# A change to a kernel

A Trainium2 kernel in raw Bass. Each change is traced through the code before it is run; then its result is given, and at the end why.

## The inputs

From the reference program:

~~~python
D_MODEL = 1024
BATCH = 1
SEQ = 512
DEPTH = 1
NORM_EPS = 1e-6
DA_HEADS = 8
DA_HEAD_DIM = 64
DA_QK_DIM = DA_HEADS * 2 * DA_HEAD_DIM
DA_V_DIM = DA_HEADS * 2 * DA_HEAD_DIM
ROPE_THETA = 10000.0
Q_BLOCK = 128
GD_HEADS = 8
GD_HEAD_K = 128
GD_HEAD_V = 128
GD_QK_DIM = GD_HEADS * GD_HEAD_K
GD_V_DIM = GD_HEADS * GD_HEAD_V
CONV_WIDTH = 4
CHUNK = 64
IN_SPLITS = (DA_QK_DIM, DA_QK_DIM, DA_V_DIM, GD_QK_DIM, GD_QK_DIM, GD_V_DIM, GD_V_DIM, GD_HEADS, GD_HEADS, D_MODEL, D_MODEL)
IN_DIM = 2 * DA_QK_DIM + DA_V_DIM + 2 * GD_QK_DIM + 2 * GD_V_DIM + 2 * GD_HEADS + 2 * D_MODEL
N_EXPERTS = 32
TOP_K = 4
D_EXPERT = 1024
SWIGLU_ALPHA = 1.702
SWIGLU_LIMIT = 7.0
EXPERT_BLOCK = 128
kernel_name = 'hybrid_diffattn_gdn_moe_block'
_drawn_inputs = setup_inputs
def setup_inputs(seed: int = 0) -> dict:
    key = jax.random.key(seed)
    ks = jax.random.split(key, 24)
    f32 = jnp.float32
    L = DEPTH
    def normal(k, shape, scale):
        return jax.random.normal(k, shape, f32) * scale
    def gain(k, shape):
        return 1.0 + 0.02 * jax.random.normal(k, shape, f32)
    dt = jnp.exp(jax.random.uniform(ks[10], (L, GD_HEADS), f32, math.log(1e-3), math.log(1e-1)))
    return {
        'x': normal(ks[0], (BATCH, SEQ, D_MODEL), 1.0),
        'mix_norm_g': gain(ks[1], (L, D_MODEL)),
        'w_in': normal(ks[2], (L, D_MODEL, IN_DIM), D_MODEL ** -0.5),
        'da_lambda_q1': normal(ks[3], (L, DA_HEAD_DIM), 0.1),
        'da_lambda_k1': normal(ks[4], (L, DA_HEAD_DIM), 0.1),
        'da_lambda_q2': normal(ks[5], (L, DA_HEAD_DIM), 0.1),
        'da_lambda_k2': normal(ks[6], (L, DA_HEAD_DIM), 0.1),
        'da_subln_g': gain(ks[7], (L, 2 * DA_HEAD_DIM)),
        'gd_conv_w': normal(ks[8], (L, CONV_WIDTH, 2 * GD_QK_DIM + GD_V_DIM), CONV_WIDTH ** -0.5),
        'gd_a_log': jnp.log(jax.random.uniform(ks[9], (L, GD_HEADS), f32, 1.0, 16.0)),
        'gd_dt_bias': dt + jnp.log(-jnp.expm1(-dt)),
        'gd_norm_g': gain(ks[11], (L, GD_HEAD_V)),
        'w_out': normal(ks[12], (L, D_MODEL, D_MODEL), D_MODEL ** -0.5),
        'ffn_norm_g': gain(ks[13], (L, D_MODEL)),
        'router_w': normal(ks[14], (L, D_MODEL, N_EXPERTS), D_MODEL ** -0.5),
        'router_b': normal(ks[15], (L, N_EXPERTS), 0.01),
        'exp_w_gate': normal(ks[16], (L, N_EXPERTS, D_MODEL, D_EXPERT), D_MODEL ** -0.5),
        'exp_b_gate': normal(ks[17], (L, N_EXPERTS, D_EXPERT), 0.01),
        'exp_w_up': normal(ks[18], (L, N_EXPERTS, D_MODEL, D_EXPERT), D_MODEL ** -0.5),
        'exp_b_up': normal(ks[19], (L, N_EXPERTS, D_EXPERT), 0.01),
        'exp_w_down': normal(ks[20], (L, N_EXPERTS, D_EXPERT, D_MODEL), D_EXPERT ** -0.5),
        'exp_b_down': normal(ks[21], (L, N_EXPERTS, D_MODEL), 0.01),
        'final_norm_g': gain(ks[22], (D_MODEL,)),
    }
def setup_inputs(seed=0):
    import zlib
    import numpy as np
    out = dict(_drawn_inputs(seed))
    spreads = {}
    factors = {'da_lambda_q2': 20.804,
     'router_b': 3.057,
     'exp_b_gate': 8.0,
     'exp_b_up': 8.0,
     'exp_b_down': 8.0,
     'final_norm_g': 7.965}
    for name, (base, spread) in spreads.items():
        noise = np.random.default_rng([zlib.crc32(name.encode()), seed]).standard_normal(out[name].shape)
        drawn = base * np.exp(spread * noise) if base else spread * noise
        out[name] = jnp.asarray(drawn.astype(out[name].dtype))
    for name, factor in factors.items():
        out[name] = (out[name] * factor).astype(out[name].dtype)
    return out
~~~

## The kernel

This version passes the check below. Parts that the changes do not touch are left out, as marked.

~~~python
import math
from contextlib import ExitStack
import numpy as np
import concourse.bass as bass
from concourse import mybir
F32 = mybir.dt.float32
F32R = mybir.dt.float32r
BF16 = mybir.dt.bfloat16
I32 = mybir.dt.int32
U32 = mybir.dt.uint32
ALU = mybir.AluOpType
ACT = mybir.ActivationFunctionType
AX = mybir.AxisListType
P = 128
D = 1024
SEQ = 512
NT = SEQ // P
KC = D // P
# ... lines 19 to 24 left out
NE, TOPK = 32, 4
# ... lines 26 to 51 left out
        self.sem, self.known, self.count, self.marks = sem, known, 0, {}
    def next(self, key=None, by=1):
        self.count += by
        self.marks[key] = self.count
        return self.sem, by
    def at(self, key):
        return self.sem, self.known.get(key, 1)
    def last(self):
        return self.sem, self.count
def layer_kernel(nc, io, known):
    signals = {}
    with ExitStack() as ctx:
# ... lines 64 to 69 left out
        h2_dram = nc.dram_tensor("h2_rows", [SEQ, D], F32, kind="Internal").ap()
# ... lines 71 to 74 left out
        tokid = sb("tokid", [P, NT * TOPK], I32)
        arena_at = -(-nc.sbuf_base // 32) * 32
        arena = sb("arena", [P, 46 * 1024])
        def place(name, word, shape, dt=F32):
            return nc.alloc_sbuf_tensor_at(name, shape, dt, offset=arena_at + 4 * word)
        K = 1024
# ... lines 81 to 83 left out
        xs = place("xs", 40 * K, [P, NT, D])
# ... lines 85 to 87 left out
        h2T = place("h2T", 24 * K, [P, KC, SEQ])
        scratch = place("scratch", 28 * K, [P, 18 * K])
        raw_w = [place(f"raw_w{r}", w * K, [P, 2 * K]) for r, w in enumerate((24, 26, 44))]
        wba_hi = place("wba_hi", 44 * K - 256, [P, KC, 2 * H], F32R)
        wba_lo = place("wba_lo", 44 * K - 128, [P, KC, 2 * H], F32R)
        CHUNK = 2048
# ... lines 94 to 100 stand in the diff
        gate_s = [sb(f"gate{k}", [P, QUART]) for k in range(2)]
        small = sb("small", [P, 1024])
        def C(name):
            a, b = CST[name]
            return cst[:, a:b]
        def G(name):
            a, b = PAR[name]
            return par[:, a:b]
        small_at = [0]
        def sm(width):
            a = small_at[0]
            small_at[0] += width
            assert small_at[0] <= 1024
            return small[:, a:a + width]
        ident = C("ident")
# ... lines 116 to 126 left out
        h2 = ob[:, :, :]
        def at_k(k, n=K):
            a = round((k - 28) * K)
            return scratch[:, a:a + n]
# ... lines 131 to 148 left out
        wdiff = [at_k(38 + k / 2, HALF) for k in range(2)]
        wT = [at_k(39 + k / 2, HALF) for k in range(2)]
        sqm = [at_k(36 + k) for k in range(2)]
# ... lines 152 to 171 stand in the diff
        ba = sm(NT * 2 * H).rearrange("p (t c) -> p t c", t=NT)
        beta, gdec, spt, spe = (sm(NT * H).rearrange("p (t h) -> p t h", t=NT) for _ in range(4))
        ealog = sm(H)
# ... lines 175 to 177 left out
        k_s, v_s, k_w, o_q, o_s = (sm(NT * H).rearrange("p (t h) -> p t h", t=NT) for _ in range(5))
        lam2, nlam = sm(2), sm(1)
        mx, nmx, esum, recs, ratio = sm(4), sm(4), sm(4), sm(4), sm(2)
# ... lines 181 to 187 stand in the diff
        lamtmp = sm(DH)
        ld_cst, ld_x, ld_ba, ld_bias, ld_rt, ld_x2, ld_g = (signal(n) for n in (
            "ld_cst", "ld_x", "ld_ba", "ld_bias", "ld_rt", "ld_x2", "ld_g"))
        ld_w = [signal(f"ld_w{s}") for s in range(3)]
        w_hi_done, w_lo_done, w_lo_pool = signal("w_hi_done"), signal("w_lo_done"), signal("w_lo_pool")
        pe_hT, pe_proj, pe_gd, pe_att, pe_mrg, pe_rt = (signal(n) for n in (
            "pe_hT", "pe_proj", "pe_gd", "pe_att", "pe_mrg", "pe_rt"))
        act_pre, act_conv, act_gd, act_att, act_mrg, act_rt = (signal(n) for n in (
            "act_pre", "act_conv", "act_gd", "act_att", "act_mrg", "act_rt"))
        dve_pre, dve_conv, dve_gd, dve_att, dve_mrg, dve_rt, dve_fin = (signal(n) for n in (
            "dve_pre", "dve_conv", "dve_gd", "dve_att", "dve_mrg", "dve_rt", "dve_fin"))
        pool_pre, pool_gd, pool_att, pool_mrg = (signal(n) for n in ("pool_pre", "pool_gd", "pool_att", "pool_mrg"))
        st_h2, st_rt, st_y, st_out, act_fin = (signal(n) for n in ("st_h2", "st_rt", "st_y", "st_out", "act_fin"))
        ld_row = [signal(f"ld_row{s}") for s in range(6)]
        x_rows, x_idx = signal("x_rows"), signal("x_idx")
        e_tr = signal("e_tr")
        ld_e = [signal(f"ld_e{r}") for r in range(6)]
        e_used, a_hi, v_lo, p_lo = signal("e_used"), signal("a_hi"), signal("v_lo"), signal("p_lo")
# ... lines 206 to 209 left out
        DA, GATE, OUT = 12, 24, 36
# ... lines 211 to 214 left out
        def w_done(s):
            return (w_lo_pool if by_pool(s) else w_lo_done).at(s)
        def w_split(e, s, small):
            if small:
                e.wait_ge(*w_hi_done.at(s))
                e.tensor_tensor(w_lo[s % 2][:, :], raw_w[s % 3][:, :], w_hi[s % 2][:, :], ALU.subtract).then_inc(*(w_lo_pool if by_pool(s) else w_lo_done).next(s))
            else:
# ... lines 222 to 224 left out
                e.activation(w_hi[s % 2][:, :], raw_w[s % 3][:, :], ACT.Copy).then_inc(*w_hi_done.next(s))
# ... lines 226 to 230 left out
        def chunk_source(e, c):
            if c < 8:
                w, hf, rows = io["w_up" if c // 2 % 2 else "w_gate"], c // 4, D // 2
                return w[bass.ds(e, 1), c % 2 * rows:(c % 2 + 1) * rows, hf * HALF:(hf + 1) * HALF].rearrange("e (c p) n -> p (e c) n", p=P)
            rows = D // 4
# ... lines 236 to 245 stand in the diff
            sp.dma_start(cst[:, :], io["cst"]).then_inc(ld_cst.sem, 16)
            sp.dma_start(par[:, :], io["par"]).then_inc(ld_cst.sem, 16)
            sp.dma_start(tokid[:, :], io["tokid"]).then_inc(ld_cst.sem, 16)
            for s, (name, c0) in enumerate(columns):
                if s >= 3:
                    sp.wait_ge(*w_done(s - 3))
                if s == DA + 2:
                    sp.wait_ge(*dve_gd.at("end"))
                    sp.wait_ge(*pool_gd.at("end"))
                sp.dma_start(by_rows(raw_w[s % 3][:, :]), io[name][:, c0:c0 + QUART].rearrange("(c p) n -> p c n", p=P)).then_inc(ld_w[s % 3].sem, 16)
                if s == 1:
                    sp.dma_start(wba[:, :, :], io["w_in"][:, C_BA:C_BA + 2 * H].rearrange("(c p) n -> p c n", p=P)).then_inc(ld_ba.sem, 16)
# ... lines 258 to 263 stand in the diff
                for c in range(12):
                    if c >= 6 or not isinstance(i, int):
# ... lines 266 to 272 stand in the diff
            with sp.If(n_extra > 0):
                with sp.Fori(NE, NBLK) as i:
                    e = sp.value_load(be[0:1, bass.ds(i - NE, 1)], min_val=0, max_val=NE - 1)
                    load_block(e, i)
            for t in range(NT):
                sp.wait_ge(*dve_fin.at(("out", t)))
                sp.dma_start(io["out"].rearrange("(t p) c -> p t c", p=P)[:, t, :], xs[:, t, :]).then_inc(st_out.sem, 16)
            sp.wait_ge(st_out.sem, 16 * NT)
        @block.gpsimd
        def _(g):
            def nxt(key=None):
                return pool_pre.next(key)
            g.memset(e_idx[:, :], 0).then_inc(*nxt())
            g.wait_ge(*pool_pre.last())
            g.dma_start(rowtok_dram.rearrange("(p b) o -> p (b o)", p=P), e_idx[:, :]).then_inc(st_rt.sem, 16)
            for r in range(2):
                g.memset(raw[r][:, 0:3], 0.0).then_inc(*nxt("pad"))
            for j, name in enumerate(("b_gate", "b_up", "b_down")):
                for part in range(3):
                    g.dma_start(bias_st[j][32 * part:32 * part + NE, :], io[name]).then_inc(ld_bias.sem, 16)
            g.wait_ge(ld_cst.sem, 48)
            g.tensor_copy(sel[:, :], C("onehot")[0:96, :]).then_inc(*nxt("bias"))
# ... lines 295 to 299 left out
            def gdn_pool(t):
                for gr in range(2):
                    hs = slice(4 * gr, 4 * gr + 4)
                    g.wait_ge(*act_gd.at(("dT", t, gr)))
                    g.tensor_tensor(dT[:, hs, :], dT[:, hs, :], over_heads(C("upper"), 4), ALU.mult).then_inc(*pool_gd.next(("dT", t, gr)))
# ... lines 305 to 311 left out
                if t > 0:
                    for gr in range(2):
# ... lines 314 to 316 left out
                        g.tensor_tensor(ob[:, t, cs], ob[:, t, cs], qs_s[:, hs, :].rearrange("p h n -> p (h n)"), ALU.add).then_inc(*pool_gd.next(("o", t, gr)))
# ... lines 318 to 320 left out
            g.memset(e_idx1, 0).then_inc(*pool_gd.next("end"))
# ... lines 322 to 325 left out
            for c in range(4):
                for t in range(NT):
# ... lines 328 to 331 left out
                    g.tensor_tensor(roped[c % 2][:, t, :], rope1[k % 2], rope2[k % 2], ALU.add).then_inc(*pool_att.next(("rope", c, t)))
            g.wait_ge(*pool_att.last())
            g.memset(e_idx1, 0).then_inc(*pool_att.next("end"))
            for s in range(GATE + 2, OUT + 2):
                w_split(g, s, True)
                for t in {GATE + 10: (0, 1), GATE + 11: (2, 3)}.get(s, ()):
                    g.wait_ge(*act_att.at(("gate", 8 * NT - 1)))
# ... lines 339 to 344 stand in the diff
            for k in range(NT * TOPK):
                g.indirect_dma_start(out=rowtok_dram[:, :], out_offset=bass.IndirectOffsetOnAxis(ap=scat[:, k:k + 1], axis=0),
                                     in_=tokid[:, k:k + 1], in_offset=None).then_inc(st_rt.sem, 16)
# ... lines 348 to 371 stand in the diff
            with g.If(n_extra > 0):
                with g.Fori(NE, NBLK) as i:
                    body(i)
                g.wait_ge(x_rows.sem, 16 * (NBLK + 1))
                g.wait_ge(st_y.sem, 16 * (NBLK + 1))
            g.wait_ge(x_rows.sem, 16 * (NE + 1))
            g.wait_ge(st_y.sem, 16 * (NE + 1))
            def collect(rows):
                for k in range(NT * TOPK):
# ... lines 381 to 383 left out
                    g.indirect_dma_start(out=ring[:, r, 0:D], out_offset=None, in_=rows,
                                         in_offset=bass.IndirectOffsetOnAxis(ap=y_idx[:, k:k + 1], axis=0)).then_inc(ld_row[r].sem, 16)
# ... lines 386 to 390 left out
        def _(a):
            a.wait_ge(ld_x.sem, 16)
            for t in range(NT):
                a.activation(xn[:, t, :], x0[:, t, :], ACT.Square, accum_out=ss[:, t:t + 1]).then_inc(*act_pre.next(("ss", t)))
# ... lines 395 to 397 left out
            for kc in range(KC):
                a.wait_ge(*pe_hT.at(kc))
                a.activation(hT_hi[:, kc, :], ps[kc][:, :], ACT.Copy, scale=G("mix_g")[:, kc:kc + 1]).then_inc(*act_pre.next(("hT", kc)))
# ... lines 401 to 404 left out
            a.activation(wba_hi[:, :, :], wba[:, :, :], ACT.Copy).then_inc(*act_pre.next("wba"))
# ... lines 406 to 408 left out
            def strength_and_decay():
                a.wait_ge(*dve_gd.at("ba"))
                a.activation(beta, ba[:, :, 0:H], ACT.Sigmoid).then_inc(*act_gd.next("beta"))
                a.activation(ealog, G("a_log"), ACT.Exp).then_inc(*act_gd.next())
# ... lines 413 to 478 left out
            for c in range(6):
                for t in range(NT):
                    if c >= 4:
                        a.wait_ge(*pe_proj.at(("da", c, t)))
                        a.activation(va[:, t, (c - 4) * HALF:(c - 3) * HALF], ps[t][:, :], ACT.Copy).then_inc(*act_att.next(("v", c - 4, t)))
                    if t % 2 == 1:
                        w_split(a, DA + 2 * c + 2 + t // 2, False)
                if 1 <= c < 5:
                    for h4 in range(4):
                        a.wait_ge(*pe_att.at(("qkT", c - 1, h4)))
                        dst = (qaT if c < 3 else kaT)[:, 4 * ((c - 1) % 2) + h4, :]
                        a.activation(dst, ps[4 + h4][:, :], ACT.Copy).then_inc(*act_att.next(("qkT", c - 1, h4)))
            def att_wT(n):
                h, i = divmod(n, NT)
                a.wait_ge(*pe_att.at(("wT", n)))
                a.activation(wT[n % 2][:, 0:(i + 1) * P], ps[4][:, 0:(i + 1) * P], ACT.Copy).then_inc(*act_att.next(("wT", n)))
            def att_out(n):
# ... lines 496 to 503 left out
                a.activation(qaT[:, h, i * P:(i + 1) * P], ps[5][:, 0:P], ACT.Copy, scale=rec).then_inc(*act_att.next(("out", n)))
# ... lines 505 to 533 left out
            a.activation(oasq, oasq, ACT.Sqrt).then_inc(*act_mrg.next("ostd"))
            for kc in range(KC):
                a.wait_ge(*pe_mrg.at(("mT", kc)))
# ... lines 537 to 542 stand in the diff
                    a.wait_ge(*act_rt.at(("ss", t - 1)))
                a.activation(junk, xs[:, t, :], ACT.Square, accum_out=ss[:, t:t + 1]).then_inc(*act_rt.next(("ss", t)))
                a.wait_ge(*dve_rt.at(("var", t)))
# ... lines 546 to 567 stand in the diff
                a.activation(ys[:, HALF:D], ps[5][:, :], ACT.Copy).then_inc(a_y.sem, 1)
# ... lines 569 to 579 stand in the diff
                to_hi(avT_hi, 0, 6, 4 * i + 3)
                w_parts(i, range(10, 11))
                a.wait_ge(v_act.sem, 8 * i + 13)
                a.activation(sg[1], gm[1], ACT.Sigmoid, scale=ALPHA).then_inc(a_sig.sem, 1)
                to_hi(xT_hi, 0, 7, 4 * i + 4)
                w_parts(i, range(11, 12))
                to_hi(xT_hi, 1, 6, 4 * i + 5)
# ... lines 587 to 593 stand in the diff
            n_extra = a.value_load(be[0:1, 15:16], min_val=0, max_val=EXTRA)
            with a.If(n_extra > 0):
                with a.Fori(NE, NBLK) as i:
                    body(i)
                    result(i)
            for t in range(NT):
# ... lines 600 to 606 stand in the diff
        @block.tensor
        def _(pe):
            pe.sem_inc(e_used.sem, 4)
# ... lines 610 to 619 left out
            def by_channel(ct):
                s, cols = ct // 2, slice(ct % 2 * P, (ct % 2 + 1) * P)
                pe.wait_ge(*w_done(s))
# ... lines 623 to 638 left out
            pe.wait_ge(*dve_pre.at(("hT", KC - 1)))
# ... lines 640 to 800 left out
            def gate_rows(k):
                for q in range(GATE_ROWS * k, GATE_ROWS * (k + 1)):
                    u, kc = divmod(q, KC)
                    g, t = divmod(u, NT)
                    if kc == 0:
                        if t == 0:
                            pe.wait_ge(*w_done(GATE + g))
# ... lines 808 to 828 left out
            pe.wait_ge(*act_att.at("end"))
# ... lines 830 to 837 left out
            for s in (OUT, OUT + 1):
                pe.wait_ge(*w_done(s))
            for kc in range(KC):
# ... lines 841 to 843 left out
                for part in range(2):
                    for t in range(NT):
                        mm = by_token(ps[t][:, part * QUART:(part + 1) * QUART], mT_hi, mT_lo, t, OUT + part, kc, part == 0, part == 1)
# ... lines 847 to 852 stand in the diff
                pe.wait_ge(*dve_mrg.at(("x1", 0, t)))
                for part in range(2):
# ... lines 855 to 890 stand in the diff
            pe.wait_ge(*pool_pre.at("bias"))
            def bias(b, e, col):
# ... lines 893 to 898 left out
            def body(i, e):
                def act_T(hf):
                    pe.wait_ge(v_act.sem, 8 * i + 4 * hf + 12)
                    if hf:
                        pe.wait_ge(v_tr.sem, 4 * i + 4)
                    for j in range(4):
                        mm = pe.transpose(ps[6 + hf][:, j * P:(j + 1) * P], av[hf][:, j * P:(j + 1) * P], ident)
                    mm.then_inc(e_tr.sem, 1)
                pe.wait_ge(v_tr.sem, 4 * i + 2)
                for s in range(4):
                    pe.wait_ge(v_act.sem, 8 * i + 4 * (s // 2) + s % 2 + 1)
                    bias(s, e, s % 2 * D + s // 2 * HALF)
                    for c in (2 * s, 2 * s + 1):
                        pe.wait_ge(*small_part(i, c))
                        for j in range(4):
                            mm = in_parts(s, xT_hi, xT_lo, 4 * (c % 2) + j, c, j * HALF, c % 2 == 1 and j == 3)
                        mm.then_inc(e_used.sem, 1)
                        if c == 6:
                            act_T(0)
                pe.wait_ge(x_rows.sem, 16 * i + 32)
                rows_T(7, 0)
                pe.wait_ge(v_y.sem, i + 1)
                pe.wait_ge(a_y.sem, i + 1)
                for nh in range(2):
                    bias(4 + nh, e, 2 * D + nh * HALF)
                pe.wait_ge(v_tr.sem, 4 * i + 3)
                for c in range(8, 12):
                    pe.wait_ge(*small_part(i, c))
                    if c == 9:
                        rows_T(6, 1)
                    if c == 10:
                        pe.wait_ge(v_tr.sem, 4 * i + 6)
                    for j in range(2):
                        for nh in range(2):
                            mm = in_parts(4 + nh, avT_hi, avT_lo, 2 * (c - 8) + j, c, j * D + nh * HALF, c == 11 and j == 1)
# ... lines 934 to 940 stand in the diff
                with pe.Fori(NE, NBLK) as i:
                    e = pe.value_load(be[0:1, bass.ds(i - NE, 1)], min_val=0, max_val=NE - 1)
                    body(i, e)
        @block.vector
        def _(v):
            v.sem_inc(v_act.sem, 8)
            v.sem_inc(v_y.sem, 1)
            def then(sig, ins, key=None):
                ins.then_inc(*sig.next(key))
                v.wait_ge(*sig.last())
# ... lines 951 to 957 left out
            for kc in range(KC):
                v.wait_ge(*act_pre.at(("hT", kc)))
                v.scalar_tensor_tensor(out=hT_lo[:, kc, :], in0=ps[kc][:, :], scalar=G("mix_g")[:, kc:kc + 1], in1=hT_hi[:, kc, :],
                                       op0=ALU.mult, op1=ALU.subtract).then_inc(*dve_pre.next(("hT", kc)))
# ... lines 962 to 965 left out
            v.tensor_tensor(wba_lo[:, :, :], wba[:, :, :], wba_hi[:, :, :], ALU.subtract).then_inc(*dve_pre.next("wba"))
# ... lines 967 to 1095 left out
                            then(dve_gd, v.tensor_copy(state[:, hs, :], bank4(4 + gr)), ("S", t, gr))
# ... lines 1097 to 1149 left out
            v.wait_ge(*pool_att.at("end"))
# ... lines 1151 to 1183 left out
            def merged_lo(kc):
                v.wait_ge(*act_mrg.at(("mT", kc)))
                v.tensor_tensor(mT_lo[:, kc, :], ps[4 + kc % 4][:, :], mT_hi[:, kc, :], ALU.subtract).then_inc(*dve_mrg.next(("mT", kc)))
# ... lines 1187 to 1194 left out
                if h:
                    merged_lo(h - 1)
            merged_lo(H - 1)
# ... lines 1198 to 1204 stand in the diff
                    xc = xs[:, t, c * HALF:(c + 1) * HALF]
                    v.tensor_tensor(xc, xc, ps[t][:, :], ALU.add).then_inc(*dve_mrg.next(("x1", c, t)))
                    if c == 0:
                        continue
                    v.wait_ge(*act_rt.at(("ss", t)))
                    sst, rst = ss[:, t:t + 1], rstd[:, t:t + 1]
                    then(dve_rt, v.tensor_scalar(sst, sst, 1.0 / D, EPS, ALU.mult, ALU.add), ("var", t))
                    v.wait_ge(*act_rt.at(("std", t)))
# ... lines 1213 to 1242 stand in the diff
            then(dve_rt, v.tensor_tensor_scan(inc, C("ones")[:, 0:NE], xb, 0.0, ALU.mult, ALU.add))
            then(dve_rt, v.tensor_tensor(shift, inc, xb, ALU.subtract))
            then(dve_rt, v.scalar_tensor_tensor(out=shift, in0=shift, scalar=float(P), in1=C("base"), op0=ALU.mult, op1=ALU.subtract))
            then(dve_rt, v.tensor_scalar(shift, shift, float(P * (NE - 1)), None, ALU.add))
            big = rt_at("big").rearrange("p (b e) -> p b e", e=NE)
            then(dve_rt, v.tensor_tensor(big, over_cols(C("iota")[:, 0:16], NE), inc.unsqueeze(1).to_broadcast([P, 16, NE]), ALU.is_ge))
            bef = rt_at("bef")
            then(dve_rt, v.tensor_reduce(bef, big, AX.X, ALU.add))
# ... lines 1251 to 1258 stand in the diff
            then(dve_rt, v.tensor_tensor(dest, dest, C("base").unsqueeze(1).to_broadcast([P, NT, NE]), ALU.add))
            hot4, dk = rt_at("hot").rearrange("p (t k e) -> p t k e", t=NT, k=TOPK), rt_at("dk")
            then(dve_rt, v.tensor_tensor(hot4, hot4, dest.unsqueeze(2).to_broadcast([P, NT, TOPK, NE]), ALU.mult))
            then(dve_rt, v.tensor_reduce(dk, hot, AX.X, ALU.add))
            then(dve_rt, v.tensor_copy(y_idx, dk))
            blk, blkf = rt_at("blk").bitcast(I32), rt_at("blkf")
# ... lines 1265 to 1270 left out
            def to_lo(dst, hi, k, bank, value):
                v.wait_ge(a_tr.sem, value)
                cols = slice(k * HALF, (k + 1) * HALF)
                v.tensor_tensor(dst[:, cols], ps[bank][:, :], hi[:, cols], ALU.subtract).then_inc(v_tr.sem, 1)
            for half in range(2):
# ... lines 1276 to 1282 stand in the diff
            def swiglu(i, hf):
                n = 8 * i + 4 * hf + 8
                v.wait_ge(e_used.sem, 12 * i + 4 * hf + 6)
                v.wait_ge(v_act.sem, n)
                v.tensor_scalar(gm[hf], ps[2 * hf][:, :], LIMIT, None, ALU.min).then_inc(v_act.sem, 1)
                v.wait_ge(e_used.sem, 12 * i + 4 * hf + 8)
                v.tensor_scalar(um[hf], ps[2 * hf + 1][:, :], LIMIT, -LIMIT, ALU.min, ALU.max).then_inc(v_act.sem, 1)
                v.wait_ge(v_act.sem, n + 2)
                v.scalar_tensor_tensor(out=um[hf], in0=um[hf], scalar=1.0, in1=gm[hf], op0=ALU.add, op1=ALU.mult).then_inc(v_act.sem, 1)
# ... lines 1292 to 1295 left out
            def result(i):
                v.wait_ge(e_used.sem, 12 * i + 16)
                v.wait_ge(st_y.sem, 16 * i + 16)
                v.tensor_copy(ys[:, 0:HALF], ps[4][:, :]).then_inc(v_y.sem, 1)
            def body(i, before=False):
                w_parts(i, range(0, 3))
                if before:
                    result(i - 1)
                w_parts(i, range(3, 8))
                swiglu(i, 0)
                w_parts(i, range(8, 10))
                to_lo(avT_lo, avT_hi, 0, 6, 4 * i + 3)
                w_parts(i, range(10, 11))
                swiglu(i, 1)
                to_lo(xT_lo, xT_hi, 0, 7, 4 * i + 4)
                to_lo(xT_lo, xT_hi, 1, 6, 4 * i + 5)
                w_parts(i, range(11, 12))
                to_lo(avT_lo, avT_hi, 1, 7, 4 * i + 6)
# ... lines 1314 to 1364 left out
def kernel(**inputs):
# ... lines 1366 to 1370 left out
    cst, tok = constants()
    conv = x["gd_conv_w"][0].reshape(4, 24, P).transpose(2, 1, 0).reshape(P, 96)
    par = np.concatenate([x["mix_norm_g"].reshape(KC, P).T, conv, rows(x["gd_a_log"]), rows(x["gd_dt_bias"]), rows(x["router_b"]),
# ... lines 1374 to 1380 stand in the diff
        nc = bacc.Bacc("TRN2", target_bir_lowering=False, num_devices=1)
        io = {name: nc.dram_tensor(f"in_{name}", a.shape, mybir.dt.from_np(a.dtype), kind="ExternalInput").ap()
              for name, a in arrays.items()}
        io["out"] = nc.dram_tensor("out_rows", (SEQ, D), F32, kind="ExternalOutput").ap()
# ... lines 1385 to 1389 left out
~~~

## The check

Each version is built for the chip and then run in the instruction-level simulator with its race detector on. The run must end, and the outputs must be finite and agree with the reference within bounds. A version can fail by a data race, a semaphore race, a deadlock, NaN or inf, wrong values, a read of memory that it has not written, or a refusal by the build. The simulator fills memory that was never written with NaN and refuses most reads of bytes that still belong to an earlier tile. The race detector takes semaphore waits and drains, with what follows from them, as order. Queue order serves between TensorE's matmuls and transposes, except in the row-tile case below; on another engine it does not order a compute instruction's write after an earlier compute instruction's read, whatever the distance. It also counts as data races, when nothing orders them, two engines on one PSUM bank and 32-partition quadrant, reads included; two matmuls from different row tiles of one tiling mode into one bank and quadrant; and two Pool instructions in which different Q7 cores both read or both write the same 16 partitions, the cores being counted from each operand's start partition. A wait on an engine's compute instruction covers its earlier compute instructions. Most reads of SBUF or PSUM bytes last written under another tensor's name are refused, padding included.

## Change 1, to the kernel above

~~~diff
--- before.py
+++ after.py
@@ -94,7 +94,7 @@
         w_hi = [place(f"w_hi{i}", w * K, [P, CHUNK], F32R) for i, w in enumerate((28, 32, 12, 16))]
         w_lo = [place(f"w_lo{i}", w * K, [P, CHUNK], F32R) for i, w in enumerate((30, 34, 14, 18))]
         xT_hi, xT_lo, avT_hi, avT_lo = (place(n, w * K, [P, D], F32R) for n, w in (
-            ("xT_hi", 45), ("xT_lo", 20), ("avT_hi", 21), ("avT_lo", 22)))
+            ("xT_hi", 39), ("xT_lo", 20), ("avT_hi", 21), ("avT_lo", 22)))
         btab = sb("btab", [96, 3 * D], BF16)
         sel = sb("sel", [96, NE], BF16)
         wba = sb("wba", [P, KC, 2 * H])
@@ -152,20 +152,22 @@
         ga = at_k(40, 4 * K).rearrange("p (t c) -> p t c", t=NT)
         gf, g2, junk = at_k(36), at_k(37), at_k(39)
         rw = at_k(38, KC * NE).rearrange("p (c e) -> p c e", c=KC)
-        rt = place("rt", 12 * K, [P, 4 * K])
+        rank_row = at_k(38.25, P)
+        rt = place("rt", 44 * K, [P, 2 * K])
         rt_cols, n = {}, 0
         for name, w in dict(scat=16, lg=128, top=32, tix=32, tixf=16, hot=512, mask=128, gsum=4, cnt=32, xb=32, inc=32, shift=32,
-                            big=512, bef=16, rank=128, dest=128, dk=16, blk=16, blkf=16).items():
+                            big=512, bef=16, rank=128, dest=128, dk=16, blk=16, blkf=16, tokf=16).items():
             rt_cols[name] = (n, n + w)
             n += w
-        assert n <= 4 * K
+        assert n <= 2 * K
         def rt_at(name):
             lo, hi = rt_cols[name]
             return rt[:, lo:hi]
-        xg = at_k(44)
+        xg = at_k(37)
         gm, sg, um, av = ([raw_ap[:, k * HALF:(k + 1) * HALF] for k in range(2)] for raw_ap in
                           (place(n, w * K, [P, D]) for n, w in (("gm", 24), ("sg", 25), ("um", 26), ("av", 27))))
         ys = place("ys", 23 * K, [P, D])
+        junk_fin = place("junk_fin", 26 * K, [P, D])
         banks = ctx.enter_context(nc.psum_tensor("banks", [P, 8, HALF], F32))
         ps = [banks[:, b, :] for b in range(8)]
         ss, rstd = sm(NT), sm(NT)
@@ -181,7 +183,7 @@
         osq, oasq = sm(NT * H), sm(NT * H)
         e_idx = sm(RT_W).bitcast(I32)
         e_idx1 = sm(1).bitcast(I32)
-        e_held = sm(1).bitcast(I32)
+        e_held, e_idx0 = sm(1).bitcast(I32), sm(1).bitcast(I32)
         y_idx = sm(NT * TOPK).bitcast(I32)
         gw = sm(NT * TOPK)
         be = sm(16).bitcast(I32)
@@ -236,10 +238,11 @@
             return io["w_down"][bass.ds(e, 1), (c - 8) * rows:(c - 7) * rows, :].rearrange("e (c p) n -> p (e c) n", p=P)
         def raw_chunk(c):
             return ring[:, c % 6, :]
-        ON_POOL = (1, 5, 9)
+        def on_pool(i):
+            return (0, 1, 2) if isinstance(i, int) and i == 0 else (1, 5, 9)
         def small_part(i, c):
-            mine = [k for k in range(12) if (k in ON_POOL) == (c in ON_POOL)]
-            return (p_lo if c in ON_POOL else v_lo).sem, len(mine) * i + mine.index(c) + 1
+            mine = [k for k in range(12) if (k in on_pool(i)) == (c in on_pool(i))]
+            return (p_lo if c in on_pool(i) else v_lo).sem, len(mine) * i + mine.index(c) + 1
         @block.sync
         def _(sp):
             sp.dma_start(x0[:, :, :], io["x"].rearrange("(t p) c -> p t c", p=P)).then_inc(ld_x.sem, 16)
@@ -258,6 +261,7 @@
             sp.wait_ge(*dve_mrg.at(("m", H - 1)))
             sp.dma_start(xs[:, :, :], io["x"].rearrange("(t p) c -> p t c", p=P)).then_inc(ld_x2.sem, 16)
             sp.dma_start(g2, io["ffn_g"].to_broadcast([P, D])).then_inc(ld_g.sem, 16)
+            sp.dma_start(rank_row, io["rank_row"].to_broadcast([P, P])).then_inc(ld_g.sem, 16)
             sp.dma_start(rw, io["router_w"].rearrange("(c p) e -> p c e", p=P)).then_inc(ld_g.sem, 16)
             sp.dma_start(gf, io["final_g"].to_broadcast([P, D])).then_inc(ld_g.sem, 16)
             def load_block(e, i):
@@ -266,7 +270,8 @@
                         sp.wait_ge(*(small_part(i, c - 6) if c >= 6 else small_part(i - 1, c + 6)))
                     sp.dma_start(raw_chunk(c).rearrange("p (c n) -> p c n", n=HALF if c < 8 else D), chunk_source(e, c)).then_inc(ld_e[c % 6].sem, 16)
             load_block(0, 0)
-            with sp.Fori(1, NE) as i:
+            load_block(1, 1)
+            with sp.Fori(2, NE) as i:
                 load_block(i, i)
             sp.wait_ge(*dve_rt.at("be"))
             n_extra = sp.value_load(be[0:1, 15:16], min_val=0, max_val=EXTRA)
@@ -339,6 +344,16 @@
                     g.tensor_scalar(ga[:, t, :], ga[:, t, :], 1.0, None, ALU.add).then_inc(*pool_mrg.next())
                     g.wait_ge(*pool_mrg.last())
                     g.tensor_tensor(heads(ga[:, t, :]), heads(ga[:, t, :]), over_heads(G("subln"), H), ALU.mult).then_inc(*pool_mrg.next(("ga", t)))
+            def w_part(i, c):
+                g.wait_ge(a_hi.sem, 12 * i + c + 1)
+                g.tensor_tensor(w_lo[c % 4][:, :], raw_chunk(c), w_hi[c % 4][:, :], ALU.subtract).then_inc(p_lo.sem, 1)
+            w_part(0, 0)
+            w_part(0, 1)
+            g.wait_ge(st_h2.sem, 16 * NT)
+            g.wait_ge(*dve_rt.at("idx0"))
+            g.indirect_dma_start(out=xg, out_offset=None, in_=h2_dram[:, :],
+                                 in_offset=bass.IndirectOffsetOnAxis(ap=e_idx0, axis=0)).then_inc(x_rows.sem, 16)
+            w_part(0, 2)
             g.wait_ge(st_rt.sem, 16)
             g.wait_ge(*dve_rt.at("dest"))
             scat = rt_at("scat").bitcast(I32)
@@ -348,24 +363,22 @@
             g.wait_ge(st_rt.sem, 16 * (NT * TOPK + 1))
             g.dma_start(e_idx[:, :], rowtok_dram.rearrange("(p b) o -> p (b o)", p=P)).then_inc(ld_rt.sem, 16)
             g.wait_ge(ld_rt.sem, 16)
-            g.wait_ge(st_h2.sem, 16 * NT)
-            g.wait_ge(*dve_rt.at("end"))
-            def gather(i, first=False):
-                g.tensor_copy(e_idx1, e_idx[:, bass.ds(i, 1)] if not first else e_idx[:, 0:1]).then_inc(x_idx.sem, 1)
-                g.wait_ge(x_idx.sem, 2 * i + 1)
+            def gather(i):
+                g.tensor_copy(e_idx1, e_idx[:, bass.ds(i, 1)]).then_inc(x_idx.sem, 1)
+                g.wait_ge(x_idx.sem, 2 * i - 1)
                 g.tensor_tensor(e_held, e_idx1, e_idx1, ALU.add).then_inc(x_idx.sem, 1)
                 g.indirect_dma_start(out=xg, out_offset=None, in_=h2_dram[:, :],
                                      in_offset=bass.IndirectOffsetOnAxis(ap=e_idx1, axis=0)).then_inc(x_rows.sem, 16)
-            gather(0, True)
-            def body(i):
+            def body(i, first=False):
                 g.wait_ge(e_tr.sem, 4 * i + 2)
                 g.wait_ge(x_rows.sem, 16 * i + 16)
-                g.wait_ge(x_idx.sem, 2 * i + 2)
+                if not first:
+                    g.wait_ge(x_idx.sem, 2 * i)
                 gather(i + 1)
-                for c in ON_POOL:
-                    g.wait_ge(a_hi.sem, 12 * i + c + 1)
-                    g.tensor_tensor(w_lo[c % 4][:, :], raw_chunk(c), w_hi[c % 4][:, :], ALU.subtract).then_inc(p_lo.sem, 1)
-            body(0)
+                if not first:
+                    for c in on_pool(i):
+                        w_part(i, c)
+            body(0, True)
             with g.Fori(1, NE) as i:
                 body(i)
             n_extra = g.value_load(be[0:1, 15:16], min_val=0, max_val=EXTRA)
@@ -537,6 +550,11 @@
                 a.activation(mT_hi[:, kc, :], ps[4 + kc % 4][:, :], ACT.Copy).then_inc(*act_mrg.next(("mT", kc)))
             for s in (OUT + 2, OUT + 3):
                 w_split(a, s, False)
+            def h2_out(t):
+                for half in range(2):
+                    a.wait_ge(*pe_rt.at(("h2T", t, half)))
+                    a.activation(h2T[:, 4 * half:4 * half + 4, t * P:(t + 1) * P], ps[4 + 2 * (t % 2) + half].rearrange("p (c n) -> p c n", c=4),
+                                 ACT.Copy).then_inc(*act_rt.next(("h2T", t, half)))
             for t in range(NT):
                 a.wait_ge(*dve_mrg.at(("x1", 1, t)))
                 if t:
@@ -546,22 +564,23 @@
                 a.activation(rstd[:, t:t + 1], ss[:, t:t + 1], ACT.Sqrt).then_inc(*act_rt.next(("std", t)))
                 a.wait_ge(*dve_rt.at(("h2", t)))
                 a.dma_start(h2_dram[t * P:(t + 1) * P, :], h2[:, t, :]).then_inc(st_h2.sem, 16)
-            for kc in range(KC):
-                a.wait_ge(*pe_rt.at(("h2T", kc)))
-                a.activation(h2T[:, kc, :], ps[4 + kc % 4][:, :], ACT.Copy).then_inc(*act_rt.next(("h2T", kc)))
+                if 0 < t:
+                    h2_out(t - 1)
+            def w_parts(i, chunks):
+                for c in chunks:
+                    a.wait_ge(ld_e[c % 6].sem, 32 * i + 16 * (c // 6) + 16)
+                    a.wait_ge(e_used.sem, 12 * i + c + 1)
+                    a.activation(w_hi[c % 4][:, :], raw_chunk(c), ACT.Copy).then_inc(a_hi.sem, 1)
+            w_parts(0, range(0, 1))
+            h2_out(NT - 1)
+            w_parts(0, range(1, 4))
             a.wait_ge(*dve_rt.at("gsub"))
             a.activation(gw, gw, ACT.Exp).then_inc(*act_rt.next("gexp"))
-            a.wait_ge(*dve_rt.at("end"))
             def to_hi(dst, k, bank, value):
                 a.wait_ge(e_tr.sem, value)
                 a.activation(dst[:, k * HALF:(k + 1) * HALF], ps[bank][:, :], ACT.Copy).then_inc(a_tr.sem, 1)
             for half in range(2):
                 to_hi(xT_hi, half, 7 - half, half + 1)
-            def w_parts(i, chunks):
-                for c in chunks:
-                    a.wait_ge(ld_e[c % 6].sem, 32 * i + 16 * (c // 6) + 16)
-                    a.wait_ge(e_used.sem, 12 * i + c + 1)
-                    a.activation(w_hi[c % 4][:, :], raw_chunk(c), ACT.Copy).then_inc(a_hi.sem, 1)
             def result(i):
                 a.wait_ge(e_used.sem, 12 * i + 16)
                 a.wait_ge(st_y.sem, 16 * i + 16)
@@ -569,11 +588,11 @@
                 a.wait_ge(v_y.sem, i + 2)
                 a.wait_ge(a_y.sem, i + 2)
                 a.dma_start(y_dram[bass.ds(i * P, P), :], ys[:, :]).then_inc(st_y.sem, 16)
-            def body(i, before=False):
-                w_parts(i, range(0, 3))
+            def body(i, before=False, early=0):
+                w_parts(i, range(early, 3))
                 if before:
                     result(i - 1)
-                w_parts(i, range(3, 8))
+                w_parts(i, range(max(early, 3), 8))
                 a.wait_ge(v_act.sem, 8 * i + 9)
                 a.activation(sg[0], gm[0], ACT.Sigmoid, scale=ALPHA).then_inc(a_sig.sem, 1)
                 w_parts(i, range(8, 10))
@@ -587,7 +606,7 @@
                 to_hi(avT_hi, 1, 7, 4 * i + 6)
             a.sem_inc(st_y.sem, 16)
             a.sem_inc(a_y.sem, 1)
-            body(0)
+            body(0, early=4)
             with a.Fori(1, NE) as i:
                 body(i, True)
             result(NE - 1)
@@ -600,7 +619,7 @@
                 a.wait_ge(*dve_fin.at(("sum", t)))
                 if t:
                     a.wait_ge(*act_fin.at(("ss", t - 1)))
-                a.activation(junk, xs[:, t, :], ACT.Square,
+                a.activation(junk_fin[:, :], xs[:, t, :], ACT.Square,
                              accum_out=ss[:, t:t + 1]).then_inc(*act_fin.next(("ss", t)))
                 a.wait_ge(*dve_fin.at(("var", t)))
                 a.activation(rstd[:, t:t + 1], ss[:, t:t + 1], ACT.Sqrt).then_inc(*act_fin.next(("std", t)))
@@ -847,6 +866,22 @@
                         if kc == KC - 1:
                             mm.then_inc(*pe_proj.next(("out", 0, t) if part else None))
                     pe_proj.marks[("used", OUT + part)] = pe_proj.count
+            def h2_T(t):
+                pe.wait_ge(*dve_rt.at(("h2", t)))
+                for half in range(2):
+                    if t >= 2:
+                        pe.wait_ge(*act_rt.at(("h2T", t - 2, half)))
+                    for j in range(4):
+                        kc = 4 * half + j
+                        mm = pe.transpose(ps[4 + 2 * (t % 2) + half][:, j * P:(j + 1) * P], h2[:, t, kc * P:(kc + 1) * P], ident)
+                    mm.then_inc(*pe_rt.next(("h2T", t, half)))
+            def logits(t):
+                for kc in range(KC):
+                    if kc % 4 == 0:
+                        pe.wait_ge(*act_rt.at(("h2T", t, kc // 4)))
+                    mm = pe.matmul(ps[t][:, 0:NE], h2T[:, kc, t * P:(t + 1) * P], rw[:, kc, :], start=kc == 0, stop=kc == KC - 1)
+                mm.then_inc(*pe_rt.next(("logits", t)))
+            pe.wait_ge(ld_g.sem, 64)
             for s in (OUT + 2, OUT + 3):
                 pe.wait_ge(*w_done(s))
             for t in range(NT):
@@ -855,36 +890,31 @@
                     for kc in range(KC):
                         mm = by_token(ps[t][:, part * QUART:(part + 1) * QUART], mT_hi, mT_lo, t, OUT + 2 + part, kc)
                 mm.then_inc(*pe_proj.next(("out", 1, t)))
-            for kc in range(KC):
-                if kc >= 4:
-                    pe.wait_ge(*act_rt.at(("h2T", kc - 4)))
-                for t in range(NT):
-                    pe.wait_ge(*dve_rt.at(("h2", t)))
-                    mm = pe.transpose(ps[4 + kc % 4][:, t * P:(t + 1) * P], h2[:, t, kc * P:(kc + 1) * P], ident)
-                mm.then_inc(*pe_rt.next(("h2T", kc)))
-            pe.wait_ge(*act_rt.at(("h2T", KC - 1)))
-            pe.wait_ge(ld_g.sem, 48)
-            for t in range(NT):
-                for kc in range(KC):
-                    mm = pe.matmul(ps[0][:, t * NE:(t + 1) * NE], h2T[:, kc, t * P:(t + 1) * P], rw[:, kc, :],
-                                   start=kc == 0, stop=kc == KC - 1)
-            mm.then_inc(*pe_rt.next("logits"))
+                if t >= 2:
+                    logits(t - 2)
+                if t >= 1:
+                    h2_T(t - 1)
+            logits(NT - 2)
+            h2_T(NT - 1)
+            logits(NT - 1)
             pe.wait_ge(*dve_rt.at("mask"))
             mask = rt_at("mask").rearrange("p (t e) -> p t e", t=NT)
+            pe.matmul(ps[0][:, 0:NT * NE], C("before"), rt_at("mask"), start=True, stop=False)
+            for u in range(NT):
+                n = NT - 1 - u
+                if n:
+                    pe.matmul(ps[0][:, (u + 1) * NE:NT * NE], C("ones"), mask[:, u:u + 1, :].to_broadcast([P, n, NE]), start=False, stop=False)
+                mm = pe.matmul(ps[0][:, NT * NE:(NT + 1) * NE], C("ones"), mask[:, u, :], start=False, stop=u == NT - 1)
+            mm.then_inc(*pe_rt.next("rank"))
+            pe.wait_ge(*dve_rt.at("hot0"))
             for t in range(NT):
-                for u in range(t + 1):
-                    pe.matmul(ps[1][:, t * NE:(t + 1) * NE], C("before") if u == t else C("ones"), mask[:, u, :],
-                              start=u == 0, stop=u == t)
-            for u in range(NT):
-                mm = pe.matmul(ps[2][:, 0:NE], C("ones"), mask[:, u, :], start=u == 0, stop=u == NT - 1)
-            mm.then_inc(*pe_rt.next("rank"))
+                mm = pe.matmul(ps[1][:, 0:1], rt_at("big")[:, t * P:(t + 1) * P], rt_at("tokf")[:, TOPK * t:TOPK * t + 1], start=t == 0, stop=t == NT - 1)
+            mm.then_inc(*pe_rt.next("idx0"))
             def rows_T(b, half):
                 for j in range(4):
                     c = 4 * half + j
                     mm = pe.transpose(ps[b][:, j * P:(j + 1) * P], xg[:, c * P:(c + 1) * P], ident)
                 mm.then_inc(e_tr.sem, 1)
-            pe.wait_ge(*act_rt.at(("h2T", KC - 1)))
-            pe.wait_ge(*dve_rt.at("end"))
             pe.wait_ge(x_rows.sem, 16)
             rows_T(7, 0)
             rows_T(6, 1)
@@ -934,7 +964,8 @@
                         if c == 9 and j == 0:
                             act_T(1)
                     mm.then_inc(e_used.sem, 1)
-            with pe.Fori(0, NE) as i:
+            body(0, 0)
+            with pe.Fori(1, NE) as i:
                 body(i, i)
             n_extra = pe.value_load(be[0:1, 15:16], min_val=0, max_val=EXTRA)
             with pe.If(n_extra > 0):
@@ -1198,7 +1229,17 @@
             for s in (OUT + 2, OUT + 3):
                 w_split(v, s, True)
             v.wait_ge(ld_x2.sem, 16)
-            v.wait_ge(ld_g.sem, 48)
+            v.wait_ge(ld_g.sem, 64)
+            lg = rt_at("lg").rearrange("p (t e) -> p t e", t=NT)
+            top = rt_at("top").rearrange("p (t k) -> p t k", t=NT)
+            tix = rt_at("tix").bitcast(U32).rearrange("p (t k) -> p t k", t=NT)
+            def best(t):
+                v.wait_ge(*pe_rt.at(("logits", t)))
+                then(dve_rt, v.tensor_tensor(lg[:, t, :], ps[t][:, 0:NE], G("router_b"), ALU.add))
+                then(dve_rt, v.max(top[:, t, :], lg[:, t, :]))
+                then(dve_rt, v.max_index(tix[:, t, :], top[:, t, :], lg[:, t, :]))
+            v.wait_ge(*w_done(OUT + 2))
+            then(dve_rt, v.tensor_copy(rt_at("tokf"), tokid[:, :]))
             for c in range(2):
                 for t in range(NT):
                     v.wait_ge(*pe_proj.at(("out", c, t)))
@@ -1213,30 +1254,33 @@
                     then(dve_rt, v.reciprocal(rst, rst))
                     v.scalar_tensor_tensor(out=h2[:, t, :], in0=xs[:, t, :], scalar=rst, in1=g2,
                                            op0=ALU.mult, op1=ALU.mult).then_inc(*dve_rt.next(("h2", t)))
-            lg = rt_at("lg").rearrange("p (t e) -> p t e", t=NT)
-            top = rt_at("top").rearrange("p (t k) -> p t k", t=NT)
-            tix = rt_at("tix").bitcast(U32).rearrange("p (t k) -> p t k", t=NT)
+                    if t >= 2:
+                        best(t - 2)
+            best(NT - 2)
+            best(NT - 1)
             gw3 = gw.rearrange("p (t k) -> p t k", t=NT)
-            v.wait_ge(*pe_rt.at("logits"))
-            then(dve_rt, v.tensor_tensor(lg, ps[0][:, 0:NT * NE].rearrange("p (t e) -> p t e", t=NT),
-                                         G("router_b").unsqueeze(1).to_broadcast([P, NT, NE]), ALU.add))
-            for t in range(NT):
-                then(dve_rt, v.max(top[:, t, :], lg[:, t, :]))
-                then(dve_rt, v.max_index(tix[:, t, :], top[:, t, :], lg[:, t, :]))
             then(dve_rt, v.tensor_tensor(gw3, top[:, :, 0:TOPK], top[:, :, 0:1].to_broadcast([P, NT, TOPK]), ALU.subtract), "gsub")
             tixf, hot = rt_at("tixf"), rt_at("hot").rearrange("p (a e) -> p a e", e=NE)
             then(dve_rt, v.tensor_copy(tixf.rearrange("p (t k) -> p t k", t=NT), tix[:, :, 0:TOPK]))
             then(dve_rt, v.tensor_tensor(hot, C("iota").unsqueeze(1).to_broadcast([P, NT * TOPK, NE]), over_cols(tixf, NE), ALU.is_equal))
             mask = rt_at("mask").rearrange("p (t e) -> p t e", t=NT)
             then(dve_rt, v.tensor_reduce(mask, rt_at("hot").rearrange("p (t k e) -> p t e k", t=NT, k=TOPK), AX.X, ALU.add), "mask")
+            rank = rt_at("rank").rearrange("p (t e) -> p t e", t=NT)
+            v.wait_ge(*pe_rt.at("rank"))
+            then(dve_rt, v.tensor_copy(rank, ps[0][:, 0:NT * NE].rearrange("p (t e) -> p t e", t=NT)))
+            for t in range(NT):
+                then(dve_rt, v.tensor_scalar(rt_at("big")[:, t * P:(t + 1) * P], rank_row, rank[:, t, 0:1], mask[:, t, 0:1],
+                                             ALU.is_equal, ALU.mult), "hot0")
+            cnt = rt_at("cnt")
+            then(dve_rt, v.tensor_copy(cnt, ps[0][:, NT * NE:(NT + 1) * NE]))
+            v.wait_ge(*pe_rt.at("idx0"))
+            then(dve_rt, v.tensor_copy(e_idx0, ps[1][:, 0:1]), "idx0")
             gsum = rt_at("gsum")
             v.wait_ge(*act_rt.at("gexp"))
             then(dve_rt, v.tensor_reduce(gsum, gw3, AX.X, ALU.add))
             then(dve_rt, v.reciprocal(gsum, gsum))
             then(dve_rt, v.tensor_tensor(gw3, gw3, over_cols(gsum, TOPK), ALU.mult))
-            cnt, xb, inc, shift = rt_at("cnt"), rt_at("xb"), rt_at("inc"), rt_at("shift")
-            v.wait_ge(*pe_rt.at("rank"))
-            then(dve_rt, v.tensor_copy(cnt, ps[2][:, 0:NE]))
+            xb, inc, shift = rt_at("xb"), rt_at("inc"), rt_at("shift")
             then(dve_rt, v.tensor_scalar(xb, cnt, float(P), None, ALU.is_gt))
             for m in range(2, NT):
                 then(dve_rt, v.scalar_tensor_tensor(out=xb, in0=cnt, scalar=float(m * P), in1=xb, op0=ALU.is_gt, op1=ALU.add))
@@ -1251,8 +1295,7 @@
             then(dve_rt, v.tensor_scalar(bef, bef, float(NE - 1), None, ALU.min))
             then(dve_rt, v.tensor_copy(bef[:, 15:16], inc[:, NE - 1:NE]))
             then(dve_rt, v.tensor_copy(be, bef), "be")
-            rank, dest = rt_at("rank").rearrange("p (t e) -> p t e", t=NT), rt_at("dest").rearrange("p (t e) -> p t e", t=NT)
-            then(dve_rt, v.tensor_copy(rank, ps[1][:, 0:NT * NE].rearrange("p (t e) -> p t e", t=NT)))
+            dest = rt_at("dest").rearrange("p (t e) -> p t e", t=NT)
             then(dve_rt, v.scalar_tensor_tensor(out=dest, in0=rank, scalar=float(P), in1=shift.unsqueeze(1).to_broadcast([P, NT, NE]),
                                                 op0=ALU.is_ge, op1=ALU.mult))
             then(dve_rt, v.tensor_tensor(dest, dest, rank, ALU.add))
@@ -1276,7 +1319,7 @@
                 to_lo(xT_lo, xT_hi, half, 7 - half, half + 1)
             def w_parts(i, chunks):
                 for c in chunks:
-                    if c in ON_POOL:
+                    if c in on_pool(i):
                         continue
                     v.wait_ge(a_hi.sem, 12 * i + c + 1)
                     v.tensor_tensor(w_lo[c % 4][:, :], raw_chunk(c), w_hi[c % 4][:, :], ALU.subtract).then_inc(v_lo.sem, 1)
@@ -1374,7 +1417,7 @@
                           rows(x["da_lambda_q1"]), rows(x["da_lambda_k1"]), rows(x["da_lambda_q2"]), rows(x["da_lambda_k2"]),
                           rows(x["da_subln_g"]), rows(x["gd_norm_g"])], axis=1)
     arrays = {"x": x["x"].reshape(SEQ, D), "cst": cst, "par": np.ascontiguousarray(par), "tokid": tok,
-              "ffn_g": x["ffn_norm_g"].reshape(1, D), "final_g": x["final_norm_g"].reshape(1, D)}
+              "rank_row": np.arange(P, dtype=np.float32).reshape(1, P), "ffn_g": x["ffn_norm_g"].reshape(1, D), "final_g": x["final_norm_g"].reshape(1, D)}
     for name, source in _IO.items():
         arrays[name] = x[source][0]
     def build(known):
~~~

### Trace

1. The hunks in order.
- `xT_hi` moves from word 45K to 39K.
- `rank_row` is new at 38.25K; `rt` moves from 12K to 44K and halves to 2K words, gaining `tokf`; `xg` moves from 44K to 37K; `junk_fin` is new at 26K.
- `e_idx0` is one more `small` column.
- `ON_POOL` becomes `on_pool(i)`: (0, 1, 2) for the integer block 0, else (1, 5, 9). `small_part` follows it.
- sync: a fourth `ld_g` load, `load_block(1, 1)` peeled, `Fori(2, NE)`.
- gpsimd: `w_part`; block 0's splits and the first gather (through `e_idx0`) come early; `x_idx` counts shift by two.
- scalar: `h2_out(t)` per token tile; `w_parts` 0 to 3 of block 0 early; `junk_fin` at the end.
- tensor: `h2_T(t)` on banks 4 to 7, `logits(t)` on bank t, rank and count in bank 0, first-block index in bank 1, body 0 peeled.
- vector: `best(t)`, `tokf`, `hot0`, `idx0`; `w_parts` skips by `on_pool(i)`.
- host: `rank_row` array.

2. Does `rt` fit? Running sum: 16, 144, 176, 208, 224, 736, 864, 868, 900, 932, 964, 996, 1508, 1524, 1652, 1780, 1796, 1812, 1828, 1844. The bound is 2048, so it fits, in 44K to 46K, which is `raw_w[2]`. The last slab there is s = 38 = OUT+2 (38 % 3 = 2). The first `rt` write follows `v.wait_ge(*w_done(OUT + 2))`, and the subtract behind it waited for `w_hi_done`, so both reads are covered. Closed.

3. Does `xg` at 37K trample `g2`? Vector reads `g2` for each h2 tile, scalar waits `("h2", t)` before each store, and Pool waits `st_h2.sem, 16 * NT` before the gather. Closed. `rank_row` occupies 38.25K to 38.375K, behind `rw` (256 words) and outside `xg`. `xT_hi` at 39K shares words with `junk`; its first write waits `e_tr`, which follows the gather and so the last h2 store. That store waited for `("h2", 3)`, behind `("ss", 3)`. Closed.

4. Do the early `w_hi` writes hit live operands? `pe.sem_inc(e_used.sem, 4)` makes the `e_used` waits of chunks 0 to 3 free. `w_hi[0]` and `w_hi[1]` held slabs 38 and 39. Scalar has passed `("x1", 1, 3)`, which rests on `("out", 1, 3)`, the last matmul of those slabs. What else occupied 12K to 20K is in left-out lines and is not judged.

5. PSUM and progress of the router. `h2_T(t)` uses banks 4+2(t%2) and the next; t = 2 waits for `("h2T", 0, half)`. `logits(t)` overwrites `ps[t]` after h2T of t, hence after vector read x1 from that bank. Trip t = 2 on PE: projection 2, `logits(0)`, `h2_T(1)`; `logits(0)` needs scalar's `h2_out(0)`, done in scalar trip 1, which needs h2 of tile 1, whose projection PE issued earlier. Trip 3 has the same shape. After the loop: `logits(2)`, `h2_T(3)`, `logits(3)`; `h2_out(2)` runs in scalar trip 3. No cycle.

6. Is the bank 0 rank group sound? The first matmul has `start=True` and covers columns 0 to 127. The Trainium skill's PSUM page says that the first matmul's flag clears the written bits of the whole bank over the quadrants it writes, so the count columns 128 to 159 are overwritten by their first matmul and then added to. Row t receives `before` of tile t plus `ones` of every earlier tile: for u = 0, columns 32 to 127 get mask 0. The values are right. Vector reads bank 0 after `"rank"` while PE writes bank 1 only. Closed.

7. First-block index. `hot0` compares a row of 0..127 with expert 0's rank and masks it; the matmul with `tokf` sums one token id per slot, 0 for unused slots. `big` is later overwritten after `"idx0"`, so PE has finished with it. Pool waits `"idx0"` before using `e_idx0`. Closed.

8. Counters on Pool. Block 0 gives `p_lo` 1, 2, 3 for chunks 0, 1, 2; block 1 counts 3·1 + index + 1 = 4, 5, 6. Vector has nine per block, with chunks 3 to 11 giving `v_lo` 1 to 9 in block 0. `gather(1)` waits `x_idx` ≥ 1, body 1 waits ≥ 2, and `gather(2)` waits ≥ 3. Consistent.

9. Now the ring loader. Lines 264 to 266 read `for c in range(12):`, `if c >= 6 or not isinstance(i, int):`, then `sp.wait_ge(*(small_part(i, c - 6) if c >= 6 else small_part(i - 1, c + 6)))`. Neither the loop line nor the condition is in the diff. What does `load_block(1, 1)` do for c = 0 to 5? The 1 is a Python int and c < 6, so the condition is False and no wait is emitted. Before the change, block 1 ran inside `Fori(1, NE)` with a register, and its chunk 0 waited for `small_part(0, 6)`.

10. Tracing the ring. `raw_chunk(c)` is `ring[:, c % 6, :]`. Block 0, c = 6 waits `p_lo` ≥ 1 and loads slot 0; c = 7 waits `p_lo` ≥ 2; c = 8 waits `p_lo` ≥ 3; c = 9 waits `v_lo` ≥ 1; c = 10, ≥ 2; c = 11, ≥ 3 (chunk 5's subtract) and loads slot 5. The next instruction on the queue is block 1's chunk 0 into slot 0, then 1 to 5 into slots 1 to 5, all unguarded.

11. Is there an indirect order? Behind `v_lo` ≥ 3 stand scalar's chunk 5 copy (`a_hi` ≥ 6) and PE's `e_used` ≥ 6. Chunk 6 is copied by scalar only after that, from slot 0, after `ld_e[0]` ≥ 32 and `e_used` ≥ 7; vector then subtracts from the same slot after `a_hi` ≥ 7. Nothing on sync's side waits for either read, nor for chunk 6's own DMA. The DMA page of the Trainium skill says that two DMAs are not ordered by sharing a queue, and that only the full completion count orders them. So the write of block 1's chunk 0 is unordered with chunk 6's write and with its reads. Slot 5 is worse: chunk 11 of block 0 and chunk 5 of block 1 are issued with only five unwaited DMAs between them.

12. Other effects of the same hole: `ld_e[0]` can receive increments of chunk 6 and of block 1's chunk 0 with no wait between, so the wait for 32 can be met by a mixture; and chunks 6 to 11 could be computed from the wrong weights. The conflicting bytes are written before the late DMA's completion increments are posted. From i = 2 on, the register makes the wait appear again, `small_part(1, c + 6)` with (1, 5, 9), so only block 1 is exposed.

13. Weighing. The router, the moved buffers and the early gather close on their waits. The unguarded reload of all six ring slots is present on every schedule, since the order is absent from the program. Scalar's and vector's reads of chunk 6 come late, behind PE's chunk 2. The forecast is a data race on `ring` between block 1's first chunk loads and block 0's chunks 6 to 11; a semaphore race on `ld_e` is the nearest rival.

Verdict before the run: it fails with a data race (chance of passing: 4 in 100).

### Result

The version failed with a data race.

~~~text
RaceCondition: Single-core race (core 0)
WRITE(ring_49) without proper synchronization with prior op READ(ring_49) which is Activation instruction #471, but this WRITE is only synchronized with Activation instructions through #470. The current op is SDMA packets on HWDGE queue of SP (qSPDynamicHW) engines 0,1,2,3,4,5,6,7,8,9,10,11,12,13,14,15 (#62 on engine 0).
Prior Instruction I-2128 : ACT Activation wait:S[e_used]>=7 out=[dt.float32r@w_hi2_64_set:[[2048, 128], [1, 2048]]] in=[dt.float32@ring_49_set:[[12288, 128], [1, 2048]], 0, 1, 0] func=ActivationFunctionType.Copy  update:S[a_hi]++1
Current Instruction I-192 :  SP DMACopy out=[dt.float32@ring_49_set:[[12288, 128], [512, 4], [1, 512]]] in=[dt.float32@in_w_gate_set+1048576:[[1024, 128], [131072, 4], [1, 512]]] queue=qSPDynamicHW mode=Copy oob_is_err=True cce_op=AluOpType.bypass single_packet=False ant_dge_precooked=True  update:S[ld_e0]+=16
~~~

## Trying a fix

Steps 9 to 11 found it: the Activation read waiting `e_used` >= 7 is block 0's chunk 6, and the SP DMA at `in_w_gate` + 1048576 is block 1's chunk 0, unguarded. The repair must restore the wait for integer block 1, as the register loop had.

~~~diff
--- before.py
+++ after.py
@@ -267,5 +267,5 @@
             def load_block(e, i):
                 for c in range(12):
-                    if c >= 6 or not isinstance(i, int):
+                    if c >= 6 or not isinstance(i, int) or i > 0:
                         sp.wait_ge(*(small_part(i, c - 6) if c >= 6 else small_part(i - 1, c + 6)))
                     sp.dma_start(raw_chunk(c).rearrange("p (c n) -> p c n", n=HALF if c < 8 else D), chunk_source(e, c)).then_inc(ld_e[c % 6].sem, 16)
~~~

Block 1's chunks 0 to 5 now wait `small_part(0, c + 6)`, which with (0, 1, 2) on Pool gives `v_lo` >= 4 to 9: vector's subtracts of chunks 6 to 11, each behind scalar's copy and the chunk's own load. No wait is circular, and registers short-circuit before `i > 0`. The remaining risk is a second fault that the early stop hid, in the moved buffers or left-out lines; passing is likelier. Chance of passing: 80 in 100.

The patched version passed the check.

The run confirms that the added order is enough for the simulator; the patched version was not run on a chip. The patch cures the fault: each of block 1's first six loads again follows the last read of its slot. The peel, the early gather and the early splits stay; only the unguarded loads of block 1, which were the fault, are given up. No other printed call passes a literal block above 0 to `load_block`.

## Why change 1 failed

The rule comes from the check: the reads are ScalarE's and VectorE's and the write is a DMA's, so only semaphore waits or drains, with what follows from them, can order the write after the reads. Before the change, block 1 had a register index, so its first six loads took the wait. A chip could be harmed too: the Trainium skill's DMA page puts any wait on the issuing sequencer, and none that covers these reads is coded before the load, so the load may replace weights not yet read. The damage itself was not run.

The trace in hindsight. The forecast was right, by the right cause. Steps 9 to 11 decided it, and they hold.

Step 12's second fault, mixed increments on `ld_e[0]`, shares the root. The patched version lacks it, since `v_lo` ≥ 4 follows scalar's wait for `ld_e[0]` ≥ 32. Its pass also settles, for the simulator, the doubts closed in steps 2 to 8, and the contents of 12K to 20K, which step 4 left open because they are in unprinted lines.

To carry over. When a trip is peeled from a register loop and called with a literal index, evaluate every build-time test on the index's type: a guard meant to exempt the first block from slot-reuse waits may exempt the peeled block too.
